# A change to a kernel

A Trainium2 kernel in raw Bass. Each change is traced through the code before it is run; then its result is given, and at the end why.

## The inputs

From the reference program:

~~~python
D_MODEL = 1024
BATCH = 1
SEQ = 512
DEPTH = 2
D_MIX = D_MODEL
MLA_HEADS = 4
MLA_NOPE = 128
MLA_ROPE = 64
MLA_V = 128
MLA_Q_RANK = 256
MLA_KV_RANK = 128
MLA_WIDTH = MLA_HEADS * MLA_V
ROPE_BASE = 10000.0
Q_BLOCK = 128
RWKV_WIDTH = D_MIX - MLA_WIDTH
RWKV_HEAD = 64
RWKV_HEADS = RWKV_WIDTH // RWKV_HEAD
DECAY_LORA = 64
AAA_LORA = 64
GATE_LORA = 128
GN_EPS = 64e-5
D_FF = 2816
CONV_W = 3
EPS = 1e-6
MLA_SIZES = (MLA_Q_RANK, MLA_KV_RANK, MLA_ROPE)
RWKV_SIZES = (RWKV_WIDTH, RWKV_WIDTH, RWKV_WIDTH, DECAY_LORA, DECAY_LORA, AAA_LORA, AAA_LORA, GATE_LORA)
MLA_IN = MLA_Q_RANK + MLA_KV_RANK + MLA_ROPE
RWKV_IN = 3 * RWKV_WIDTH + 2 * DECAY_LORA + 2 * AAA_LORA + GATE_LORA
D_IN = MLA_IN + RWKV_IN
kernel_name = 'hybrid_mla_rwkv7_convffn_adaln_encoder'
~~~

The reference program's inputs, by name, type and shape:

~~~text
x: float32 [1, 512, 1024]
c: float32 [1, 1024]
positions: int32 [1, 512]
ada_w: float32 [2, 1024, 6144]
ada_b: float32 [2, 6144]
w_in: float32 [2, 1024, 2368]
mla_q_norm: float32 [2, 256]
mla_w_uq: float32 [2, 256, 768]
mla_kv_norm: float32 [2, 128]
mla_w_ukv: float32 [2, 128, 1024]
mla_out_norm: float32 [2, 512]
rwkv_mu: float32 [2, 2, 1920]
rwkv_w0: float32 [2, 2, 512]
rwkv_w2: float32 [2, 2, 64, 512]
rwkv_a0: float32 [2, 2, 512]
rwkv_a2: float32 [2, 2, 64, 512]
rwkv_g2: float32 [2, 128, 512]
rwkv_k_k: float32 [2, 512]
rwkv_k_a: float32 [2, 512]
rwkv_r_k: float32 [2, 8, 64]
rwkv_gn_g: float32 [2, 512]
rwkv_gn_b: float32 [2, 512]
w_out: float32 [2, 1024, 1024]
ffn_w_up: float32 [2, 1024, 5632]
ffn_conv_w: float32 [2, 3, 2816]
ffn_conv_b: float32 [2, 2816]
ffn_w_down: float32 [2, 2816, 1024]
final_norm: float32 [1024]
~~~

## The kernel

This version passes the check below. Parts that the changes do not touch are left out, as marked.

~~~python
import numpy as np
import concourse.bass as bass
from concourse import mybir
from contextlib import ExitStack
F32 = mybir.dt.float32
F32R = mybir.dt.float32r
I32 = mybir.dt.int32
ALU = mybir.AluOpType
ACT = mybir.ActivationFunctionType
AX = mybir.AxisListType
P = 128
DM, SEQ, DEPTH = 1024, 512, 2
KD = DM // P
# ... lines 14 to 19 left out
NCH = SEQ // C
# ... lines 21 to 42 left out
K_ID, K_ONE, K_BD, K_SWAP, K_CEN, K_GM, K_SCAN, K_FREQ, K_SIGN, K_EPS, K_GNEPS, K_KKEPS, K_HEAD, K_GAIN = (
# ... lines 44 to 47 left out
        self.sem, self.names, self.turn = sem, names, 0
        self.index = {n: i for i, n in enumerate(names)}
        assert len(self.index) == len(names)
    def one(self, name):
        assert self.names[self.turn % len(self.names)] == name, (name, self.names[self.turn % len(self.names)])
        self.turn += 1
        return 1
    def at(self, name, rnd):
        return (rnd + 1) * len(self.names) + (self.index[name] + 1)
    def before(self, name, rnd):
        return rnd * len(self.names) + (self.index[name] + 1)
def trunk(nc, x, c, pos, cst, prm, tiles, mlp, ada, mlaw, lora, out):
    ctx = ExitStack()
    with ctx:
# ... lines 62 to 67 left out
        def steps(name, names):
            return Steps(ctx.enter_context(nc.semaphore(name)), names)
# ... lines 70 to 81 left out
        X = sb("x_res", KD * SEQ)
        Y, Y_R = two_names("y_mix", KD * SEQ)
        CST = sb("constants", NCST)
# ... lines 85 to 89 left out
        SQ = sb("squares", 2 * SEQ)
# ... lines 91 to 97 left out
        PS = [ctx.enter_context(nc.psum_tensor(f"bank{i}", [P, 512], F32)) for i in range(3)]
# ... lines 99 to 102 left out
        xk = lambda k: X[:, k * SEQ:(k + 1) * SEQ]
        yk = lambda k: Y[:, k * SEQ:(k + 1) * SEQ]
        at = lambda t, b: t[:, bass.ds(b * SEQ, SEQ)]
        col = lambda t, i: t[:, bass.ds(i, 1)] if not isinstance(i, int) else t[:, i:i + 1]
        ident = CST[:, K_ID:K_ID + P]
        ones = CST[:, K_ONE:K_ONE + P]
# ... lines 109 to 120 left out
        sq = [SQ[:, i * SEQ:(i + 1) * SEQ] for i in range(2)]
# ... lines 122 to 124 left out
        H = WORK[:, 0:KD * SEQ]
        hk = lambda k: H[:, k * SEQ:(k + 1) * SEQ]
# ... lines 127 to 147 left out
        QPR, QPE = sq
# ... lines 149 to 153 left out
        SQ_STAT = sq + [LAT[:, 2, :]]
# ... lines 155 to 181 left out
        YS, YQ = sq
# ... lines 183 to 202 left out
        pos_in, c_in = sem("pos_in"), sem("c_in")
        mla_in, lora_in, out_done = sem("mla_in"), sem("lora_in"), sem("out_done")
        cact_done, mod_kept = sem("cact_done"), sem("mod_kept")
        x_ready = steps("x_ready", [f"x{k}" for k in range(KD)])
        tile_done = steps("tile_done", [f"t{k}" for k in range(3)])
        ada_done = steps("ada_done", ["a0", "a1"])
# ... lines 209 to 214 stand in the diff
        spl_q = steps("spl_q", [f"t{k}" for k in range(3)])
        y_a = steps("y_a", [f"y{k}" for k in range(KD)])
        y_v = steps("y_v", [f"y{k}" for k in range(KD)])
        msp_a = steps("msp_a", ["h0", "h1"])
        msp_q = steps("msp_q", ["l0"])
        msp_v = steps("msp_v", ["l1"])
# ... lines 221 to 227 left out
        sta_p = steps("sta_p", ["s0", "s1", "s2", "perm"] + [f"s{i}" for i in range(3, 7)])
# ... lines 229 to 233 left out
        att_p = ["qA", "qB", "qp", "kA", "kB", "v0", "v1", "perm"]
        for i in range(10):
            if i < 8:
                att_p.append(f"sc{i}")
# ... lines 238 to 241 left out
            if i >= 2:
                att_p.append(f"tr{i - 2}")
                att_a.append(f"pt{i - 2}")
            if i >= 8:
                att_p.append(f"pv{i - 8}")
        att_v += ["o0", "o1"]
        att_a, att_v, att_p = steps("att_a", att_a), steps("att_v", att_v), steps("att_p", att_p)
        on_a = steps("on_a", [f"sq{i}" for i in range(4)] + ["ln", "rs"])
        on_p = steps("on_p", [f"s{i}" for i in range(4)])
        on_v = steps("on_v", [f"y{i}" for i in range(4)])
        D2, H2 = range(2), range(2)
        ear_p = steps("ear_p", ["W0", "W1", "A0", "A1"])
# ... lines 254 to 258 left out
        bon_v, bon_p = steps("bon_v", ["kbs", "kbr", "bon"]), steps("bon_p", ["BON"])
        tri_p, tri_a = steps("tri_p", ["B0", "B1"]), steps("tri_a", [f"B{d}{e}" for d in D2 for e in D2])
# ... lines 261 to 263 left out
        lev_p = steps("lev_p", ["X0", "X1", "T0", "T1", "Z0", "Z1"])
        lev_a = steps("lev_a", ["X0", "X1", "D0", "D1", "T0", "T1", "Z0", "Z1"])
        sc_p = steps("sc_p", ["G0", "K0", "G1", "L0", "K1"] + [n for s in range(NCH) for n in ([f"R{s}"] if s else []) + [f"SA{s}"]
# ... lines 267 to 270 left out
        tl_p, tl_a = steps("tl_p", ["cen", "GV", "gate"]), steps("tl_a", ["y", "sq", "cp", "ln", "rs"])
        tl_v = steps("tl_v", ["g1", "g2", "gt"])
        lane_v = sem("lane_v")
        up_p = steps("up_p", ["g0", "v0", "g1", "v1"])
        up_a = steps("up_a", ["cv0", "th0", "cv1", "th1"])
        up_v = steps("up_v", [f"{n}{q}" for q in range(2) for n in ("c1", "c2", "s", "a")])
        dnw_p = steps("dnw_p", ["w"])
        down_p = steps("down_p", [f"m{m}" for m in range(KD)])
# ... lines 279 to 281 left out
        def credit(eng, mine):
            for s in mine:
                eng.sem_inc(s.sem, len(s.names))
        block = ctx.enter_context(nc.Block())
        @block.sync
        def _(sp):
# ... lines 288 to 298 left out
            def load_tile(l, t):
                sp.wait_ge(tile_done.sem, l * NTILE + t + (3 + 1))
# ... lines 301 to 312 left out
            for l in range(DEPTH):
# ... lines 314 to 330 left out
                sp.wait_ge(att_p.sem, att_p.before("v1", l * 2))
                sp.dma_start(MW, mlaw[l, 0]).then_inc(mla_in, 16)
                for b in range(RB):
                    for i in range(3 if b < RB - 1 else 0):
                        sp.wait_ge(tile_done.sem, l * NTILE + b * 3 + (7 + i + 4))
# ... lines 336 to 344 left out
                for hp in range(HEADS // 2):
                    if hp:
                        sp.wait_ge(att_p.sem, att_p.before("v1", l * 2 + hp))
# ... lines 348 to 352 left out
                sp.wait_ge(att_p.sem, att_p.at("pv1", l * 2 + 1))
# ... lines 354 to 368 left out
                def slot_split(u):
                    sp.wait_ge(msp_q.sem, msp_q.at("l0", u + l * NMLP))
# ... lines 371 to 403 left out
                sp.wait_ge(ring_in[s], 16 * (DEPTH * NTILE // 3 + 1))
            for u in range(2):
                sp.wait_ge(ada_in[u], 16 * (24 * (DEPTH - 1) + 4))
            for k in range(KD):
                sp.wait_ge(x_ready.sem, x_ready.at(f"x{k}", 2 * DEPTH + 1))
                sp.dma_start(out[k], xk(k)).then_inc(out_done, 16)
# ... lines 410 to 416 stand in the diff
                mm(out, w_hi, x_hi, start=start, stop=False)
                mm(out, w_hi, x_lo, start=False, stop=False)
                return mm(out, w_lo, x_hi, start=False, stop=stop)
            def own(s, ins, name):
                ins.then_inc(s.sem, s.one(name))
            def rwkv_early(it, b, i):
                n, x = (("W", XW), ("A", XA))[i]
                for d in D2:
# ... lines 425 to 429 left out
                    own(ear_p, mm(PS[EARLY_BANK(it)[d]][:, :], l_rw[rows, b, i, :], mix(x)[rows, :], start=True, stop=True), f"{n}{d}")
            def rwkv_triangle(it, d):
# ... lines 432 to 434 left out
                for c in range(NCH):
                    if c == 0 and d == 1 and it % RB:
                        pe.wait_ge(tri_a.sem, tri_a.at("B01", it))
                    for q in range(2):
                        for e in range(2):
                            rows = slice(64 * e, 64 * e + 64)
                            z = ZR[it % 2][d][rows, c, :, :].rearrange("p a t -> p (a t)")
                            last = mm(PS[TRI_BANK(it, d)[e]][32 * q:32 * q + 32, c * C:(c + 1) * C],
                                      BK[it % 2][d][rows, c, 0, 32 * q:32 * q + 32], z[:, 32 * q:32 * q + 64], start=True, stop=True)
                own(tri_p, last, f"B{d}")
            def rwkv_bonus(it):
# ... lines 446 to 449 left out
                own(bon_p, mm(PS[5][:, :], head_ones, KDD[0], start=True, stop=True), "BON")
            def keep_clock(it, stage, count):
                pe.wait_ge(inv_v.sem, inv_v.at(stage, it))
                for _ in range(count):
                    mm(PS[1][:, :], ident, scan_mask, start=True, stop=True)
            def level_turn(it):
                pe.wait_ge(inv_v.sem, inv_v.at("out", it))
                for d in D2:
                    for m in range(16 * d, 16 * d + 16):
                        last = pe.transpose(PS[LEVEL_BANK(it) + d][0:32, (m % 16) * 32:(m % 16) * 32 + 32], XD[0:32, m, :], ident[0:32, 0:32])
                    own(lev_p, last, f"X{d}")
            def level_low(it):
                pe.wait_ge(lev_a.sem, lev_a.at("X1", it))
                for i in range(16):
                    for d in D2:
                        m = 16 * d + i
                        ins = mm(PS[LEVEL_BANK(it) + d][64 * d + 32:64 * d + 64, i * 32:i * 32 + 32], LB[0:32, m, 32:64], X0T[0:32, m, :],
                                 start=True, stop=True)
                        if i == 15:
                            own(lev_p, ins, f"T{d}")
            def level_join(it):
                pe.wait_ge(lev_a.sem, lev_a.at("T1", it))
                for d in D2:
                    for c in range(NCH):
                        for e in range(2):
                            m = mi(d, e, c)
                            ins = mm(PS[LEVEL_BANK(it) + e][64 * e:64 * e + 32, (d * NCH + c) * 32:(d * NCH + c) * 32 + 32], X0T[32:64, m, :],
                                     XD[32:64, m, :], start=True, stop=True)
                            if d == 1 and c == NCH - 1:
                                own(lev_p, ins, f"Z{e}")
# ... lines 480 to 487 left out
            def out_norm_sums(l):
                for i in range(4):
                    pe.wait_ge(on_a.sem, on_a.at(f"sq{i}", l))
                    mm(PS[1][:, :], ones, ON_SQ[i], start=(i == 0), stop=(i == 3)).then_inc(on_p.sem, on_p.one(f"s{i}"))
# ... lines 492 to 494 left out
            def scan_gram(it, s):
# ... lines 496 to 501 left out
                for d in D2:
                    for h in range(2):
                        for e in range(2):
                            rows, half = slice(64 * e, 64 * e + 64), slice(64 * h, 64 * h + 64)
                            last = mm(PS[3 + e][half, d * P:(d + 1) * P], BK[p][d][rows, s, h, :], ZR[p][d][rows, s, :, :].rearrange("p a t -> p (a t)"),
                                      start=True, stop=True)
                own(sc_p, last, f"G{s}")
            def scan_tokens(it, b, s):
# ... lines 510 to 519 left out
                own(sc_p, pe.transpose(PS[7][:, 3 * P:4 * P], VBR[p][:, C * s:C * s + P], ident), f"K{s}")
            def scan_values(it, s):
                pe.wait_ge(sc_v.sem, sc_v.at(f"G{s}", it))
                pe.wait_ge(sc_a.sem, sc_a.at(f"T{s}", it))
                for d, e in pairs:
                    last = mm(corner(PS[0], d, e), GR[s % 3][:, e, d, 0:C], TV[s % 2][:, 1, d, e * C:(e + 1) * C],
                              start=(d == 0), stop=(s == 0), skip_group_check=True)
                own(sc_p, last, f"L{s}")
# ... lines 528 to 530 left out
            def scan_state(it, s):
                cur = SM[s % 2]
                pe.wait_ge(sc_v.sem, sc_v.at(f"S{s - 1}", it))
                for d, e in pairs:
                    rows = slice(64 * e, 64 * e + 64)
                    last = mm(corner(PS[0], d, e), ZR[it % 2][d][rows, s, 0, :], cur[rows, d, :], start=False, stop=True, skip_group_check=True)
                own(sc_p, last, f"R{s}")
                for d, e in pairs:
                    rows = slice(64 * e, 64 * e + 64)
                    mm(PS[2][rows, natural(s, d)], cur[rows, d, :], ZR[it % 2][d][rows, s, 1, :], start=False, stop=False, skip_group_check=True)
                if s < NCH - 1:
                    for e in range(2):
                        rows = slice(64 * e, 64 * e + 64)
                        mm(PS[1][rows, 2 * P:3 * P], ident[rows, 64 * e:64 * e + 64], cur[rows].rearrange("p d v -> p (d v)"), start=True,
                           stop=False, skip_group_check=True)
            def scan_solve(it, s):
# ... lines 547 to 550 left out
                for d, e in pairs:
                    rows = slice(64 * e, 64 * e + 64)
                    last = mm(corner(PS[1], d, e), XT[it % 2][rows, d, s, :], RHS[rows, d, :], start=(s in (0, NCH - 1) and d == 0), stop=True,
                              skip_group_check=True)
                own(sc_p, last, f"SA{s}")
            def scan_update(it, s):
                pe.wait_ge(sc_a.sem, sc_a.at(f"SA{s}", it))
                t = TV[s % 2]
                if s < NCH - 1:
                    for d, e in pairs:
                        last = mm(corner(PS[1][:, 2 * P:3 * P], d, e), t[:, 0, d, e * C:(e + 1) * C], t[:, 1, d, e * C:(e + 1) * C],
                                  start=False, stop=True, skip_group_check=True)
                    own(sc_p, last, f"S{s}")
# ... lines 564 to 567 left out
                for d, e in pairs:
                    last = mm(PS[2][64 * e:64 * e + 64, natural(s, d)], t[:, 1, d, e * C:(e + 1) * C], GR[s % 3][:, e, d, C:2 * C],
                              start=(s == 0 and d == 0), stop=(s == NCH - 1), skip_group_check=True)
                return last
            def tail_centre(it):
                pe.wait_ge(tl_a.sem, tl_a.at("y", it))
                pe.wait_ge(tl_v.sem, tl_v.before("gt", it))
                own(tl_p, mm(PS[5][:, :], centre, YS, start=True, stop=True), "cen")
            def tail_variance(it):
                pe.wait_ge(tl_a.sem, tl_a.at("sq", it))
                own(tl_p, mm(PS[6][:, :], head_ones, YQ, start=True, stop=True), "GV")
            def tail_gate(it, b):
                pe.wait_ge(tl_a.sem, tl_a.at("ln", it))
                own(tl_p, mm(PS[6][:, :], l_rw[:, b, 2, :], mix(XG), start=True, stop=True), "gate")
            def rwkv_round(l, cur, nxt):
# ... lines 583 to 620 left out
                own(sc_p, last, "Y")
# ... lines 622 to 631 left out
                    if cur == 0:
                        pe.wait_ge(on_a.sem, on_a.at("ln", l))
                    else:
                        keep_clock(new, "join", 3)
                    level_turn(new)
                    level_rest(new, nxt, early)
# ... lines 638 to 643 stand in the diff
            def products(t, bank, hi, lo, first, last):
                for k in range(first, last):
                    ins = mm3(PS[bank][:, :], ring_h[t % 3][:, k, :], ring_l[t % 3][:, k, :], hi(k), lo(k), k == 0, k == KD - 1)
                if last == KD:
                    ins.then_inc(tile_done.sem, tile_done.one(f"t{t % 3}"))
            def project(l, t, bank, part):
                pe.wait_ge(spl_q.sem, l * NTILE + t + (1 + 3))
# ... lines 651 to 653 left out
            def out_start(l, m, first, last):
                if first == 0:
                    pe.wait_ge(spl_q.sem, l * NTILE + NPROJ + m + (1 + 3))
                pe.wait_ge(y_v.sem, y_v.at(f"y{last - 1}", l))
                products(NPROJ + m, OUT_BANK[m], yhk, ylk, first, last)
            for l in range(DEPTH):
                if l == 0:
                    norm_sums(0)
                pe.wait_ge(spl_q.sem, l * NTILE + 2 + 3)
                for k in range(KD):
                    pe.wait_ge(nrm_v.sem, nrm_v.at(f"l{k}", 2 * l))
                    for t in range(2):
                        last = mm3(PS[t][:, :], ring_h[t][:, k, :], ring_l[t][:, k, :], hhk(k), hlk(k), k == 0, k == KD - 1)
                        if k == KD - 1:
                            last.then_inc(tile_done.sem, tile_done.one(f"t{t}"))
                for t in range(2, 7):
                    project(l, t, t, lambda k: None)
                for i in range(3):
                    pe.wait_ge(sta_a.sem, sta_a.at(f"sq{i}", l))
                    mm(PS[i // 2][:, :], ones, SQ_STAT[i], start=(i != 1), stop=(i != 0)).then_inc(sta_p.sem, sta_p.one(f"s{i}"))
                pe.wait_ge(in_a.sem, in_a.at("raw3", l))
                mm(PS[2][:, :], swap, RAW[:, 3, :], start=True, stop=True).then_inc(sta_p.sem, sta_p.one("perm"))
                first = l * RB
                for b in range(RB):
                    for i in range(3):
# ... lines 679 to 686 left out
                        pe.wait_ge(spl_q.sem, l * NTILE + b * 3 + (t + 1 + 3))
# ... lines 688 to 691 left out
                        last.then_inc(tile_done.sem, tile_done.one(f"t{t % 3}"))
                    pe.wait_ge(sta_a.sem, sta_a.at(f"sq{3 + b}", l))
                    if b == 2:
                        pe.wait_ge(sta_v.sem, sta_v.at("kp2", l))
                    mm(PS[b][:, :], head_ones, sq[b % 2], start=True, stop=True).then_inc(sta_p.sem, sta_p.one(f"s{3 + b}"))
                def weighted(e, first_kb, last_kb):
                    for kb in range(first_kb, last_kb):
                        last = mm(PS[(4, 2)[e]][:, :], VT_A[:, kb, e * P:(e + 1) * P], PTb[e][:, kb, :], start=(kb == 0), stop=(kb == 3))
                    return last
                for hp in range(HEADS // 2):
# ... lines 702 to 709 left out
                    for j, name in enumerate(("qA", "qB", "qp")):
# ... lines 711 to 714 left out
                        for k in range(2):
                            last = mm(PS[j][:, :], wq[:, k, j * P:(j + 1) * P], LAT[:, k, :], start=(k == 0), stop=(k == 1))
                        last.then_inc(att_p.sem, att_p.one(name))
# ... lines 718 to 723 left out
                    for j, name in enumerate(("kA", "kB")):
                        mm(PS[3 + j][:, :], wkv[:, j * P:(j + 1) * P], LAT[:, 2, :], start=True,
                           stop=True).then_inc(att_p.sem, att_p.one(name))
                    for j in range(2):
                        for u in range(2):
                            tb = 2 * j + u
                            last = mm(PS[5 + j][:, u * 256:(u + 1) * 256], LAT[:, 2, tb * P:(tb + 1) * P], wkv[:, 256:512],
                                      start=True, stop=True)
                        last.then_inc(att_p.sem, att_p.one(f"v{j}"))
                    pe.wait_ge(att_a.sem, att_a.at("qp", it))
                    mm(PS[7][:, :], swap, QPR, start=True, stop=True).then_inc(att_p.sem, att_p.one("perm"))
# ... lines 735 to 741 left out
                    for i in range(10):
                        if i < 8:
# ... lines 744 to 747 left out
                            mm(bank[:, :], QN[:, e, qb * P:(qb + 1) * P], KN[:, e, :], start=True, stop=False)
                            mm(bank[:, :], QPE[:, qb * P:(qb + 1) * P], KPE[e], start=False,
                               stop=True).then_inc(att_p.sem, att_p.one(f"sc{i}"))
                        if i >= 2:
# ... lines 752 to 757 left out
                            last.then_inc(att_p.sem, att_p.one(f"tr{j}"))
# ... lines 759 to 773 left out
                        if i == 8:
                            weighted(0, 2, 4).then_inc(att_p.sem, att_p.one("pv0"))
                    pe.wait_ge(att_a.sem, att_a.at("pt7", it))
                    if hp == 0:
                        weighted(1, 0, 4).then_inc(att_p.sem, att_p.one("pv1"))
                    else:
# ... lines 780 to 786 left out
                        weighted(1, 3, 4).then_inc(att_p.sem, att_p.one("pv1"))
# ... lines 788 to 805 left out
                for m in range(2, KD):
                    pe.wait_ge(spl_q.sem, l * NTILE + NPROJ + m + (1 + 3))
# ... lines 808 to 810 left out
                    norm_sum(2 * l + 1, m - 2)
                for k in (KD - 2, KD - 1):
                    norm_sum(2 * l + 1, k)
                def up_tile(i, q):
                    pe.wait_ge(up_v.sem, up_v.before(f"a{q}", l * (NF // 2) + i))
                    for half, part in enumerate((msp_q, msp_v)):
# ... lines 817 to 820 left out
                        last.then_inc(up_p.sem, up_p.one(f"{'gv'[half]}{q}"))
                pe.wait_ge(up_v.sem, up_v.before("a0", l * (NF // 2)))
                pe.wait_ge(msp_q.sem, msp_q.at("l0", l * NMLP))
                pe.wait_ge(msp_v.sem, msp_v.at("l1", l * NMLP))
                for k in range(KD):
                    pe.wait_ge(nrm_v.sem, nrm_v.at(f"l{k}", 2 * l + 1))
                    for half in range(2):
                        last = mm3(PS[half][:, :], MW_H[0][:, half, k, :], MW_L[0][:, half, k, :], hhk(k), hlk(k), k == 0, k == KD - 1)
                        if k == KD - 1:
                            last.then_inc(up_p.sem, up_p.one(f"{'gv'[half]}0"))
# ... lines 831 to 834 left out
                def down_tile(w, q, first, final):
                    for j, part in enumerate((msp_q, msp_v)):
                        pe.wait_ge(part.sem, part.at(f"l{j}", w + (l * NMLP + NUP)))
                        pe.wait_ge(act_v.sem, act_v.at(f"l{j}", w + l * NDN))
                        for m in range(KD):
                            if first and j == 0 and m == 4:
                                pe.wait_ge(up_v.sem, up_v.at("a1", (l + 1) * (NF // 2) - 1))
                            last = mm3(PS[DN_BANK[m]][:, :], MW_H[q][:, j, m, :], MW_L[q][:, j, m, :], ACT_H[q][:, j, :], act_lo(w, j),
# ... lines 843 to 850 stand in the diff
                down_tile(0, 0, True, False)
                down_tile(1, 1, False, False)
                with pe.Fori(1, NDN // 2) as i:
                    for q in range(2):
# ... lines 855 to 861 stand in the diff
            F = act.activation
            act.wait_ge(c_in, 16)
            F(TANH_C, CACT, ACT.Tanh, scale=0.5).then_inc(pro_a.sem, pro_a.one("tanh"))
            act.wait_ge(const_in, 16)
            act.wait_ge(x_in, 16)
            def trig():
# ... lines 868 to 874 left out
                F(ring_h[t % 3], ring[t % 3], ACT.Identity).then_inc(spl_a.sem, spl_a.one(f"t{t % 3}"))
            def split_half(q, half):
                F(MW_H[q][:, half], MW_IN[q][:, half], ACT.Identity).then_inc(msp_a.sem, msp_a.one(f"h{half}"))
            def split_mlp(l, pair, q):
                act.wait_ge(mlp_in[q], (l * (NMLP // 2 + 1 - q) + pair + 1) * 16)
                for half in range(2):
# ... lines 881 to 886 stand in the diff
            def norm(n, h=True, first=0, last_but_one=lambda: None, second_half=lambda: None, before_rows=lambda: None):
                if n and n % 2 == 0:
                    logs_next()
                for k in range(first, KD):
                    if k == KD - 1:
                        last_but_one()
                    square(n, k)
# ... lines 894 to 900 stand in the diff
                if h is False:
                    return
                before_rows()
                for k in range(KD):
                    act.wait_ge(nrm_v.sem, nrm_v.at(f"t{k}", n))
                    F(hhk(k), hk(k), ACT.Identity, bias=MOD[:, h + k:h + k + 1]).then_inc(nrm_a.sem, nrm_a.one(f"h{k}"))
            def own(s, ins, name):
                ins.then_inc(s.sem, s.one(name))
            def early_decay(it, b):
                act.wait_ge(bon_p.sem, bon_p.before("BON", it))
                for d in D2:
                    act.wait_ge(ear_p.sem, ear_p.at(f"W{d}", it))
                    own(ear_a, F(LW[d], facing(PS[EARLY_BANK(it)[d]][:, :], d), ACT.Tanh, bias=col(DR, b + DRV["w0h"] + 4 * d), scale=0.5), f"W{d}")
            def early_shift(it):
                for d in D2:
                    act.wait_ge(ear_a.sem, ear_a.at(f"W{d}", it))
                    own(ear_a, F(LW[d], LW[d], ACT.Identity, bias=ones[:, 0:1]), f"l{d}")
            def early_rate(it, b):
                for d in D2:
                    act.wait_ge(ear_p.sem, ear_p.at(f"A{d}", it))
# ... lines 921 to 930 left out
            def backward_values(it, b):
                act.wait_ge(sc_p.sem, sc_p.before(f"K{NCH - 1}", max(it - 1, 0)))
# ... lines 933 to 935 left out
            def triangle(it, d):
                act.wait_ge(tri_p.sem, tri_p.at(f"B{d}", it))
# ... lines 938 to 956 left out
            def level_turn(it):
                for d in D2:
                    act.wait_ge(lev_p.sem, lev_p.at(f"X{d}", it))
                    own(lev_a, F(X0T[0:32, 16 * d:16 * d + 16, :], sixteen(PS[LEVEL_BANK(it) + d][0:32, :]), ACT.Identity), f"X{d}")
            def level_low(it):
                for d in D2:
                    act.wait_ge(lev_p.sem, lev_p.at(f"T{d}", it))
                    own(lev_a, F(X0T[32:64, 16 * d:16 * d + 16, :], sixteen(PS[LEVEL_BANK(it) + d][64 * d + 32:64 * d + 64, :]), ACT.Identity), f"T{d}")
            def level_join(it):
                for e in range(2):
                    act.wait_ge(lev_p.sem, lev_p.at(f"Z{e}", it))
# ... lines 968 to 978 left out
            def scan_ring(it, s):
                act.wait_ge(sc_p.sem, sc_p.at(f"K{s}", it))
                own(sc_a, F(TV[s % 2].rearrange("p u d x -> p (u d x)"), PS[7][:, :], ACT.Identity), f"T{s}")
            def scan_state(it, s):
                act.wait_ge(sc_p.sem, sc_p.at(f"R{s}" if s else "L0", it))
                own(sc_a, F(RHS.rearrange("p d v -> p (d v)"), PS[0][:, 0:P], ACT.Identity), f"R{s}")
            def scan_solve(it, s):
                act.wait_ge(sc_p.sem, sc_p.at(f"SA{s}", it))
# ... lines 987 to 990 left out
            def tail_take(it):
                act.wait_ge(sc_p.sem, sc_p.at("Y", it))
                act.wait_ge(tl_p.sem, tl_p.before("cen", it))
                own(tl_a, F(YS, PS[2][:, :], ACT.Identity), "y")
            def tail_square(it):
                logs_next()
                act.wait_ge(tl_p.sem, tl_p.at("cen", it))
                own(tl_a, F(YQ, PS[5][:, :], ACT.Square), "sq")
# ... lines 999 to 1001 left out
            def tail_log(it):
                act.wait_ge(tl_p.sem, tl_p.at("GV", it))
# ... lines 1004 to 1065 left out
            def out_norm_square(l, i):
# ... lines 1067 to 1069 left out
                F(ON_SQ[i], yk(i), ACT.Square).then_inc(on_a.sem, on_a.one(f"sq{i}"))
            def out_norm_log(l):
                act.wait_ge(on_p.sem, on_p.at("s3", l))
# ... lines 1073 to 1078 left out
            for l in range(DEPTH):
# ... lines 1080 to 1089 left out
                for j in range(4):
                    split_tile(l, j + 2)
                    act.wait_ge(tile_done.sem, l * NTILE + (j + 1 + 3))
                    F(RAW[:, j, :], PS[j][:, :], ACT.Identity).then_inc(in_a.sem, in_a.one(f"raw{j}"))
                for i in range(3):
                    act.wait_ge(in_a.sem, in_a.at(f"raw{i}", l))
                    F(SQ_STAT[i], RAW[:, i, :], ACT.Square).then_inc(sta_a.sem, sta_a.one(f"sq{i}"))
                if l == 0:
                    trig()
                for j, name in enumerate(("xw", "xa", "xg")):
                    split_tile(l, j + 6)
                    act.wait_ge(tile_done.sem, l * NTILE + (4 + j + 1 + 3))
# ... lines 1102 to 1108 left out
                for i in range(2):
                    act.wait_ge(sta_p.sem, sta_p.at(f"s{i + 1}", l))
# ... lines 1111 to 1115 left out
                def kk_log(b):
                    act.wait_ge(sta_p.sem, sta_p.at(f"s{3 + b}", l))
# ... lines 1118 to 1123 left out
                for b in range(RB):
                    for i, name in enumerate("rkv"):
# ... lines 1126 to 1129 left out
                        if i == 2:
                            act.wait_ge(sta_v.sem, sta_v.at(f"kk{b}", l))
                            act.wait_ge(sta_p.sem, sta_p.at(f"s{1 + b}" if b >= 2 else "s1", l))
                            F(sq[b % 2], mix(KK0 + b), ACT.Square).then_inc(sta_a.sem, sta_a.one(f"sq{3 + b}"))
                        act.wait_ge(tile_done.sem, l * NTILE + b * 3 + (7 + i + 1 + 3))
# ... lines 1135 to 1154 left out
                for hp in range(HEADS // 2):
                    it = l * 2 + hp
                    act.wait_ge(att_p.sem, att_p.before("pv1", it))
                    for j, (name, dst) in enumerate((("qA", QN[:, 0, :]), ("qB", QN[:, 1, :]), ("qp", QPR))):
                        act.wait_ge(att_p.sem, att_p.at(name, it))
                        F(dst, PS[j][:, :], ACT.Identity, scale=SCALE).then_inc(att_a.sem, att_a.one(name))
                    for j, name in enumerate(("kA", "kB")):
                        act.wait_ge(att_p.sem, att_p.at(name, it))
                        F(KN[:, j, :], PS[3 + j][:, :], ACT.Identity).then_inc(att_a.sem, att_a.one(name))
                    for j in range(2):
                        act.wait_ge(att_p.sem, att_p.at(f"v{j}", it))
# ... lines 1166 to 1174 left out
                    for i in range(10):
                        if i < 8:
                            act.wait_ge(att_v.sem, att_v.at(f"nm{i}", it))
                            if i >= 3:
                                act.wait_ge(att_p.sem, att_p.at(f"tr{i - 3}", it))
                            F(PB[i % 3], PS[(0, 1, 7)[i % 3]][:, :], ACT.Exp, bias=nmax[:, i:i + 1],
                              accum_out=rsum[:, i:i + 1]).then_inc(att_a.sem, att_a.one(f"ex{i}"))
                        if i >= 2:
                            j = i - 2
                            e, qb = divmod(j, 4)
                            act.wait_ge(att_p.sem, att_p.at(f"tr{j}", it))
# ... lines 1186 to 1229 left out
                def first_half():
                    act.wait_ge(tile_done.sem, (l + 1) * NTILE + 3)
# ... lines 1232 to 1238 left out
                def up_tile(i, q, acts_too):
                    it = l * (NF // 2) + i
                    if q == 0:
                        act.wait_ge(up_p.sem, up_p.before("v1", it))
                        split_mlp(l, i, 1)
                    else:
                        act.wait_ge(up_p.sem, up_p.at("v0", it))
                        split_mlp(l, i + 1, 0)
                    act.wait_ge(up_p.sem, up_p.at(f"g{q}", it))
# ... lines 1248 to 1261 left out
                act.wait_ge(up_p.sem, up_p.at("v1", (l + 1) * (NF // 2) - 1))
                split_mlp(l, NUP // 2, 1)
                act.wait_ge(up_v.sem, up_v.at("a1", (l + 1) * (NF // 2) - 1))
                with act.Fori(1, NDN // 2) as i:
                    for q in range(2):
                        act.wait_ge(dnw_p.sem, dnw_p.at("w", l * (NDN - 1) + i * 2 + (q - 2)))
                        split_acts(i * 2 + q, q)
                        split_mlp(l, i + NUP // 2, q)
                act.wait_ge(dnw_p.sem, dnw_p.at("w", l * (NDN - 1) + NDN - 3))
# ... lines 1271 to 1274 left out
        def _(dve):
            credit(dve, [x_ready, ada_done, pro_v, nrm_v, lay_v, in_v, rkv_v, sta_v, att_v, on_v, pre_v, bon_v, inv_v, sc_v, tl_v, up_v, y_v, msp_v, act_v])
# ... lines 1277 to 1281 left out
            STT(CACT, TANH_C, 1.0, CACT, ALU.add, ALU.mult).then_inc(cact_done, 1)
            dve.wait_ge(cact_done, 1)
            def ada_cols(j, rnd, slots=ADA):
                if not (isinstance(rnd, int) and rnd == 0):
                    dve.wait_ge(mod_kept, rnd)
                for u in range(2):
                    if slots is ADA:
                        dve.wait_ge(ada_in[u], (rnd - 19) * 16)
                    dve.tensor_tensor_reduce(out=slots[u], in0=slots[u], in1=CACT, scale=0.5, scalar=0.0, op0=ALU.mult,
                                             op1=ALU.add, accum_out=dots[:, u:u + 1]).then_inc(ada_done.sem, ada_done.one(f"a{u}"))
# ... lines 1292 to 1303 left out
            def angles():
# ... lines 1305 to 1319 left out
                for dst, quarter in ((sin, 0.0), (cos, 0.25)):
# ... lines 1321 to 1326 left out
                    if quarter:
                        TSC(dst, dst, float(np.pi / 2), limit, ALU.add, ALU.min).then_inc(pro_v.sem, pro_v.one("s14"))
# ... lines 1329 to 1334 left out
            def lanes_ready():
                dve.memset(XL[:, :], 0.0).then_inc(lane_v, 1)
                dve.wait_ge(lane_v, 1)
                dve.tensor_copy(XL[:, :].rearrange("p (a x) -> p a x", x=33)[:, :, 0], ones[:, 0:32]).then_inc(lane_v, 1)
# ... lines 1339 to 1348 left out
            def queries(it, b, d):
                Z, R = ZR[it % 2][d][:, :, 0, :], ZR[it % 2][d][:, :, 1, :]
# ... lines 1351 to 1359 left out
            def removals(it, b, d):
                B = BK[it % 2][d][:, :, 0, :]
# ... lines 1362 to 1375 left out
            def bonus_end(it, b):
                dve.wait_ge(bon_p.sem, bon_p.at("BON", it))
# ... lines 1378 to 1408 left out
            def inverse_16_first(it):
# ... lines 1410 to 1412 left out
                own(inv_v, dve.tensor_reduce(LT[:, 0:64], LTMP[:, 0:512].rearrange("p (x j) -> p x j", j=8), AX.X, ALU.add), "t8")
# ... lines 1414 to 1418 left out
            def inverse_16_end(it):
                dve.wait_ge(inv_v.sem, inv_v.at("n8", it))
                own(inv_v, dve.tensor_reduce(square(XL, 8, 8, 8), cube(512, 8, 8, 8), AX.X, ALU.add), "x8")
# ... lines 1422 to 1429 left out
            def inverse_32_mid(it):
                dve.wait_ge(inv_v.sem, inv_v.at("m16", it))
                own(inv_v, dve.tensor_reduce(t16, cube(0, 8, 16, 16), AX.X, ALU.add), "t16")
# ... lines 1433 to 1438 left out
            def inverse_32_end(it):
                for h in range(2):
                    dve.wait_ge(inv_v.sem, inv_v.at(f"n16{h}", it))
                    own(inv_v, dve.tensor_reduce(square(XL, 16 + 8 * h, 8, 8), cube(512 * h, 8, 8, 8 + 8 * h), AX.X, ALU.add), f"x16{h}")
                dve.wait_ge(inv_v.sem, inv_v.at("x161", it))
                own(inv_v, dve.tensor_copy(square(XL, 272, 8, 16, lower), square(XL, 16, 8, 16, upper)), "join")
            def inverse_out(it):
                dve.wait_ge(lev_p.sem, lev_p.before("Z1", it))
# ... lines 1447 to 1454 left out
            def scan_ring(it, s):
                dve.wait_ge(sc_p.sem, sc_p.at(f"G{s}", it))
                own(sc_v, TTT(GR[s % 3].rearrange("p e d x -> p e (d x)"), PAIR[:, :, 0:256], gmask.unsqueeze(1).to_broadcast([P, 2, 256]), ALU.mult),
                    f"G{s}")
            def scan_state(it, s):
                dve.wait_ge(sc_p.sem, sc_p.at(f"S{s}", it))
                own(sc_v, TTT(SM[(s + 1) % 2], PS[1][:, 2 * P:3 * P].rearrange("p (d v) -> p d v", d=2),
                              EM[it % 2][:, :, s].unsqueeze(2).to_broadcast([P, 2, C]), ALU.mult), f"S{s}")
            def tail_norm(it, b):
                dve.wait_ge(tl_p.sem, tl_p.at("gate", it))
# ... lines 1465 to 1467 left out
                own(tl_v, STT(YQ, YQ, col(PR, b + PRM["gn_b"]), yk(4 + b), ALU.add, ALU.add), "g2")
# ... lines 1469 to 1473 left out
            def rwkv_round(l, cur, nxt):
# ... lines 1475 to 1524 left out
                if build:
                    scan_ring(new, 0)
                    if early:
                        dve.wait_ge(sc_p.sem, sc_p.at("Y", it))
# ... lines 1529 to 1549 left out
            def norm_rows(n, sc, sh):
                def rest(k):
                    dve.wait_ge(nrm_a.sem, nrm_a.at(f"h{k}", n))
                    STT(hlk(k), hk(k), MOD[:, sh + k:sh + k + 1], plain(hhk(k)), ALU.add, ALU.subtract).then_inc(
                        nrm_v.sem, nrm_v.one(f"l{k}"))
                dve.wait_ge(nrm_a.sem, nrm_a.at("rstd", n))
                for k in range(KD):
                    STT(hk(k), xk(k), MOD[:, sc + k:sc + k + 1], rs[1], ALU.mult, ALU.mult).then_inc(nrm_v.sem, nrm_v.one(f"t{k}"))
# ... lines 1558 to 1563 left out
            def shift(bank, dst, j, s, a, b, rnd):
                STT(dst[:, 1:SEQ], PS[bank][:, 0:SEQ - 1], col(PR, j + PRM["mu0"]), dst[:, 1:SEQ], ALU.mult, ALU.add).then_inc(s.sem, s.one(a))
                dve.wait_ge(s.sem, s.at(a, rnd))
                return STT(dst[:, 0:SEQ - 1], PS[bank][:, 1:SEQ], col(PR, j + PRM["mu1"]), dst[:, 0:SEQ - 1], ALU.mult, ALU.add)
# ... lines 1568 to 1570 left out
            def layer_params(l):
# ... lines 1572 to 1575 left out
                lay(TTT(MOD[:, 0:16], MODR[:, 0:16], PR[:, 0:16], ALU.add), "modA", l)
                lay(TSC(MOD[:, 8:16], MOD[:, 8:16], 1.0, None, ALU.add), "modA1", l)
                lay(TSC(dcol("w0h", 16), pcol("w0", 16), 0.5, None, ALU.mult), "w0h", l)
                lay(TSC(dcol("ka_h", 4), pcol("k_a", 4), 0.5, None, ALU.mult), "kah", l)
                lay(TSC(dcol("ka_c", 4), pcol("k_a", 4), -0.5, 1.0, ALU.mult, ALU.add), "kac", l)
                lay(TSC(dcol("r_kh", 4), pcol("r_k", 4), 0.5, None, ALU.mult), "rkh", l)
                lay(TTT(dcol("mu_c", 15), pcol("mu0", 15), pcol("mu1", 15), ALU.add), "mu01", l)
                lay(TSC(dcol("mu_c", 15), dcol("mu_c", 15), -1.0, 1.0, ALU.mult, ALU.add), "muc", l)
            for l in range(DEPTH):
# ... lines 1585 to 1600 left out
                TSC(mix(XG), mix(XG), 1.0, 0.5, ALU.add, ALU.mult).then_inc(in_v.sem, in_v.one("sxg"))
# ... lines 1602 to 1605 left out
                dve.wait_ge(sta_p.sem, sta_p.at("perm", l))
# ... lines 1607 to 1609 left out
                TTT(EARLY1, EARLY1, EARLY2, ALU.add).then_inc(sta_v.sem, sta_v.one("kp3"))
# ... lines 1611 to 1649 left out
                for hp in range(HEADS // 2):
# ... lines 1651 to 1654 left out
                    dve.wait_ge(att_p.sem, att_p.at("perm", it))
# ... lines 1656 to 1659 left out
                    TTT(QPE, KT1, KT2, ALU.add).then_inc(att_v.sem, att_v.one("rp3"))
                    for i in range(10):
                        if i < 8:
                            dve.wait_ge(att_p.sem, att_p.at(f"sc{i}", it))
# ... lines 1664 to 1702 left out
                    def output(e):
                        dve.wait_ge(att_p.sem, att_p.at(f"pv{e}", it))
# ... lines 1705 to 1725 left out
                lay(TTT(MOD[:, 16:40], MODR[:, 16:40], PR[:, 16:40], ALU.add), "modB", l)
                lay(TSC(MOD[:, 32:40], MOD[:, 32:40], 1.0, None, ALU.add), "modB1", l)
# ... lines 1728 to 1731 left out
                for m in range(KD):
                    dve.wait_ge(tile_done.sem, l * NTILE + (NPROJ + m + 1 + 3))
                    STT(xk(m), PS[OUT_BANK[m % 4]][:, :], MOD[:, 16 + m:17 + m], xk(m), ALU.mult, ALU.add).then_inc(x_ready.sem, x_ready.one(f"x{m}"))
# ... lines 1735 to 1741 left out
                def up_tile(i, first, q, ada_from, acts_too):
# ... lines 1743 to 1745 left out
                    STT(CV[q][:, 1:SEQ], PS[2 * q][:, 0:SEQ - 1], col(PR, i * 2 + (PRM["conv_w"] + 2 * first + q)),
                        CV[q][:, 1:SEQ], ALU.mult, ALU.add).then_inc(up_v.sem, up_v.one(f"c1{q}"))
                    dve.wait_ge(up_v.sem, up_v.at(f"c1{q}", it))
                    STT(CV[q][:, 0:SEQ - 1], PS[2 * q][:, 1:SEQ], col(PR, i * 2 + (PRM["conv_w"] + 2 * NF + 2 * first + q)),
                        CV[q][:, 0:SEQ - 1], ALU.mult, ALU.add).then_inc(up_v.sem, up_v.one(f"c2{q}"))
# ... lines 1751 to 1755 left out
                    STT(TH[q], TH[q], 1.0, CV[q], ALU.add, ALU.mult).then_inc(up_v.sem, up_v.one(f"s{q}"))
                    dve.wait_ge(up_v.sem, up_v.at(f"s{q}", it))
                    dve.wait_ge(up_p.sem, up_p.at(f"v{q}", it))
# ... lines 1759 to 1771 left out
                lay(TTT(MOD[:, 40:48], MODR[:, 40:48], PR[:, 40:48], ALU.add), "modC", l)
# ... lines 1773 to 1791 left out
                for m in range(KD):
                    dve.wait_ge(down_p.sem, down_p.at(f"m{m}", l))
                    STT(xk(m), PS[DN_BANK[m]][:, :], MOD[:, 40 + m:41 + m], xk(m), ALU.mult, ALU.add).then_inc(
                        x_ready.sem, x_ready.one(f"x{m}"))
            dve.wait_ge(nrm_a.sem, nrm_a.at("rstd", 2 * DEPTH))
            for k in range(KD):
                STT(xk(k), xk(k), CST[:, K_GAIN + k:K_GAIN + k + 1], rs[1], ALU.mult, ALU.mult).then_inc(
# ... lines 1799 to 1805 stand in the diff
                pool.tensor_tensor(ring_l[s], ring[s], plain(ring_h[s]), ALU.subtract).then_inc(spl_q.sem, spl_q.one(f"t{s}"))
            def rest_mlp(n, q):
                pool.wait_ge(msp_a.sem, msp_a.at("h0", n))
                pool.tensor_tensor(MW_L[q][:, 0], MW_IN[q][:, 0], plain(MW_H[q][:, 0]), ALU.subtract).then_inc(
                    msp_q.sem, msp_q.one("l0"))
            for l in range(DEPTH):
                with pool.Fori(0, (NPROJ + 2) // 3) as i:
                    for t in range(3):
                        rest_tile(t, l * NTILE + i * 3 + t)
                pool.wait_ge(att_p.sem, att_p.at("pv1", l * 2 + 1))
                settle(pool, "pool")
                for t in range(NPROJ + 2, NTILE):
                    rest_tile(t, l * NTILE + t)
                rest_mlp(l * NMLP, 0)
# ... lines 1820 to 1825 stand in the diff
def _columns(v):
    return np.ascontiguousarray(v.reshape(-1, P).T)
def _constants():
    cst = np.zeros((P, NCST), np.float32)
    i = np.arange(P)
    cst[:, K_ID:K_ID + P] = np.eye(P)
# ... lines 1832 to 1902 left out
~~~

## The check

Each version is built for the chip and then run in the instruction-level simulator with its race detector on. The run must end, and the outputs must be finite and agree with the reference within bounds. A version can fail by a data race, a semaphore race, a deadlock, NaN or inf, wrong values, a read of memory that it has not written, or a refusal by the build. The simulator fills memory that was never written with NaN and refuses most reads of bytes that still belong to an earlier tile. The race detector takes semaphore waits and drains, with what follows from them, as order. Queue order serves between TensorE's matmuls and transposes, except in the row-tile case below; on another engine it does not order a compute instruction's write after an earlier compute instruction's read, whatever the distance. It also counts as data races, when nothing orders them, two engines on one PSUM bank and 32-partition quadrant, reads included; two matmuls from different row tiles of one tiling mode into one bank and quadrant; and two Pool instructions in which different Q7 cores both read or both write the same 16 partitions, the cores being counted from each operand's start partition. A wait on an engine's compute instruction covers its earlier compute instructions. Most reads of SBUF or PSUM bytes last written under another tensor's name are refused, padding included.

## Change 1, to the kernel above

~~~diff
--- before.py
+++ after.py
@@ -209,6 +209,7 @@
         pro_v = steps("pro_v", [f"s{i}" for i in range(17)])
         pro_a = steps("pro_a", ["tanh", "sin", "cos"])
         nrm_a = steps("nrm_a", [f"sq{k}" for k in range(KD)] + ["ln", "rstd"] + [f"h{k}" for k in range(KD)])
+        end_p, end_q = steps("end_p", ["s01", "s23", "s4", "s5", "s6", "s7"]), steps("end_q", ["s01", "s23"])
         nrm_p = steps("nrm_p", [f"sum{k}" for k in range(KD)])
         nrm_v = steps("nrm_v", ["t0"] + [n for k in range(1, KD) for n in (f"t{k}", f"l{k - 1}")] + [f"l{KD - 1}"])
         spl_a = steps("spl_a", [f"t{k}" for k in range(3)])
@@ -410,7 +411,7 @@
             sp.wait_ge(out_done, 16 * KD)
         @block.tensor
         def _(pe):
-            credit(pe, [tile_done, nrm_p, sta_p, att_p, on_p, ear_p, bon_p, tri_p, lev_p, sc_p, tl_p, up_p, dnw_p, down_p])
+            credit(pe, [tile_done, nrm_p, end_p, sta_p, att_p, on_p, ear_p, bon_p, tri_p, lev_p, sc_p, tl_p, up_p, dnw_p, down_p])
             mm = pe.matmul
             pe.wait_ge(const_in, 16)
             def mm3(out, w_hi, w_lo, x_hi, x_lo, start, stop):
@@ -638,6 +639,13 @@
             def norm_sum(n, k):
                 pe.wait_ge(nrm_a.sem, nrm_a.at(f"sq{k}", n))
                 mm(PS[7][:, :], ones, sq[k % 2], start=(k == 0), stop=(k == KD - 1)).then_inc(nrm_p.sem, nrm_p.one(f"sum{k}"))
+            def end_sum(l, name):
+                k = int(name[-1])
+                if len(name) > 2:
+                    pe.wait_ge(end_q.sem, end_q.at(name, l))
+                else:
+                    pe.wait_ge(nrm_a.sem, nrm_a.at(f"sq{k}", 2 * l + 2))
+                mm(PS[7][:, :], ones, hk(int(name[1])), start=(name == "s01"), stop=(name == "s7")).then_inc(end_p.sem, end_p.one(name))
             def norm_sums(n):
                 for k in range(KD):
                     norm_sum(n, k)
@@ -843,8 +851,8 @@
                                        first and j == 0, final and j == 1)
                             if final and j == 1:
                                 last.then_inc(down_p.sem, down_p.one(f"m{m}"))
-                                if m >= 3:
-                                    norm_sum(2 * l + 2, m - 3)
+                                if m >= KD - 3:
+                                    end_sum(l, ("s01", "s23", "s4")[m - KD + 3])
                     if not final:
                         last.then_inc(dnw_p.sem, dnw_p.one("w"))
                 act_lo = lambda w, j: MIX_R[:, bass.ds(w * (2 * SEQ) + j * SEQ, SEQ)]
@@ -855,7 +863,7 @@
                         down_tile(i * 2 + q, q, False, False)
                 down_tile(NDN - 1, 0, False, True)
                 for k in range(KD - 3, KD):
-                    norm_sum(2 * l + 2, k)
+                    end_sum(l, f"s{k}")
         @block.scalar
         def _(act):
             credit(act, [pro_a, nrm_a, in_a, rkv_a, sta_a, att_a, on_a, ear_a, pre_a, vr_a, tri_a, inv_a, lev_a, sc_a, tl_a, up_a, spl_a, y_a, msp_a, act_a])
@@ -881,6 +889,9 @@
                     split_half(q, half)
             def square(n, k):
                 act.wait_ge(x_ready.sem, x_ready.at(f"x{k}", n))
+                if n and n % 2 == 0:
+                    F(hk(k), xk(k), ACT.Square).then_inc(nrm_a.sem, nrm_a.one(f"sq{k}"))
+                    return
                 if k >= 2:
                     act.wait_ge(nrm_p.sem, nrm_p.at(f"sum{k - 2}", n))
                 F(sq[k % 2], xk(k), ACT.Square).then_inc(nrm_a.sem, nrm_a.one(f"sq{k}"))
@@ -894,7 +905,10 @@
                     if k == first and (n == 0 or n % 2):
                         logs_next()
                 second_half()
-                act.wait_ge(nrm_p.sem, nrm_p.at(f"sum{KD - 1}", n))
+                if n and n % 2 == 0:
+                    act.wait_ge(end_p.sem, end_p.at("s7", n // 2 - 1))
+                else:
+                    act.wait_ge(nrm_p.sem, nrm_p.at(f"sum{KD - 1}", n))
                 F(rs[0], PS[7][:, :], ACT.Ln, bias=k_eps, scale=1.0 / DM).then_inc(nrm_a.sem, nrm_a.one("ln"))
                 act.wait_ge(nrm_a.sem, nrm_a.at("ln", n))
                 F(rs[1], rs[0], ACT.Exp, scale=-0.5).then_inc(nrm_a.sem, nrm_a.one("rstd"))
@@ -1799,7 +1813,7 @@
                     x_ready.sem, x_ready.one(f"x{k}"))
         @block.gpsimd
         def _(pool):
-            credit(pool, [spl_q, msp_q])
+            credit(pool, [spl_q, msp_q, end_q])
             def rest_tile(t, n):
                 s = t % 3
                 pool.wait_ge(spl_a.sem, n + (1 + 3))
@@ -1820,6 +1834,9 @@
                 with pool.Fori(0, NMLP // 2) as i:
                     for q in range(2):
                         rest_mlp(l * NMLP + i * 2 + (1 + q), 1 - q)
+                for k in (0, 2):
+                    pool.wait_ge(nrm_a.sem, nrm_a.at(f"sq{k + 1}", 2 * l + 2))
+                    pool.tensor_tensor(hk(k), hk(k), hk(k + 1), ALU.add).then_inc(end_q.sem, end_q.one(f"s{k}{k + 1}"))
 def _blocks(w, starts, width=P):
     rows = w.shape[0]
     return np.stack([w[:, s:s + width].reshape(rows // P, P, width).transpose(1, 0, 2) for s in starts])
~~~

### Trace

1. Hunks in order.
 - Semaphores: adds `end_p` (6 names: s01, s23, s4, s5, s6, s7) and `end_q` (2 names). `nrm_p` keeps its 8 names.
 - PE credit: `end_p` is credited with 6.
 - PE: a new `end_sum(l, name)` multiplies `ones` by `hk(int(name[1]))` into PS[7] and increments `end_p`.
 - PE `down_tile`: in the final half, m = 5, 6, 7 issue s01, s23, s4 in place of `norm_sum(2*l+2, m-3)`.
 - PE after `down_tile(NDN - 1, ...)`: s5, s6, s7 replace three `norm_sum(2*l+2, k)`.
 - ACT `square`: for even n > 0 it writes `hk(k)` and returns without a wait on `nrm_p`.
 - ACT `norm`: for even n > 0 it waits on `end_p` s7 at round n//2 - 1, otherwise on `nrm_p`.
 - Pool: `end_q` is credited with 2. After the MLP loop come two in-place adds, hk(0)+hk(1) and hk(2)+hk(3).

2. Names and operands of the new sum. `int(name[-1])` gives 1, 3, 4, 5, 6, 7 and `int(name[1])` gives 0, 2, 4, 5, 6, 7. The pair sums wait on `end_q.at(name, l)`, the singles on `nrm_a.at(sq{k}, 2l+2)`. `start` is set on s01 and `stop` on s7. The issue order s01, s23, s4, s5, s6, s7 is the order of `end_p`, so the assertion in `one` holds. All six terms cover the eight squares.

3. `end_p` and `end_q` values. For l = 0, `end_p` starts at 6 and s7 takes it to 12; ACT waits for `at("s7", 0)` = 6 + 6 = 12. For l = 1 (n = 4) it waits for 18 and the count reaches 18. `end_q` starts at 2: s01 at l = 0 asks 3, s23 asks 4, and pool supplies them; l = 1 asks 5 and 6. These counts are consistent.

4. Does the end sum hang at n = 2? At m = 5, PE waits for s01, which needs sq0 and sq1. They need x0 and x1, which come from `down_p` m0 and m1, already issued. At m = 7, s4 needs x4 from m4, also issued. Pool reaches its adds once its MLP rests are done, and those feed the very last `down_tile`. No cycle shows here.

5. Pool operands. The adds use SBUF fp32 for both inputs and the output, with no PSUM; this is legal for GpSimd. Each Q7 core works on its own 16 partitions, and input and output start at the same partition. The pool wait on `sq{k+1}` covers the earlier square on ACT as well. The later writer of `hk(k)` is DVE's `STT(hk(k), xk(k), ...)`. It follows `nrm_a` rstd, which follows `end_p` s7 and hence PE's reads and pool's writes. H lives in WORK; whether another name of WORK is still live during the down phase is in left-out lines, so that stays undecided.

6. PSUM bank 7. The old code issued its first bank-7 sum at m = 3 and the new one issues it at m = 5, so it starts no earlier in the PE stream. ACT's Ln reads PS[7] after s7. Nothing is lost there.

7. Which waits still count rounds of `nrm_p`? The removed calls were all of `norm_sum(2*l+2, k)`: m - 3 for m = 3..7 gave k = 0..4, and the tail gave k = 5..7. So `nrm_p` no longer receives its eight increments for n = 2 or n = 4. The remaining producers are `norm_sums(0)` and `norm_sum(2*l+1, ...)` for l = 0, 1, so rounds n = 0, 1, 3.

8. Do the consumers' values account for that? `at(name, rnd)` is `(rnd + 1) * 8 + index + 1`, with the true round number and nothing subtracted. By hand:
 - Credit: 8.
 - n = 0 adds 8, giving 16. ACT's `at("sum7", 0)` = 16. Met.
 - n = 1 adds 8, giving 24. `at("sum7", 1)` = 24. Met.
 - n = 2 adds nothing, so it stays at 24. ACT takes the `end_p` branch. Met.
 - n = 3: `square(3, 2)` waits for `at("sum0", 3)` = 32 + 1 = 33. PE has issued at most sum0 and sum1, so the count is 26.

9. Could ACT be called with another number at the second norm of layer 1? The same n feeds `x_ready.at(f"x{k}", n)`, `nrm_a.at(f"sq{k}", n)` on PE with 2l+1, and `nrm_v.at(..., 2 * l + 1)`. Those semaphores still advance in every round, so n must be 3. The call line on ACT is left out, yet a renumbered n would break those waits, and the diff changes no such call.

10. Could `norm` skip the wait in `square` through `first`? Even so, its own line `act.wait_ge(nrm_p.sem, nrm_p.at(f"sum{KD - 1}", n))` asks for 40 at n = 3. All eight sums of that round would take the count only to 24 + 8 = 32, so the wait can never be met.

11. What follows the stall? ACT blocks at sq2 of n = 3. PE's `norm_sum(3, 2)` waits for `nrm_a.at("sq2", 3)`, which ACT will not issue. DVE then waits for rstd, and SP waits for the later `x_ready`. All engines stop.

12. Weighing. The certain fault is a count one round (8) short on `nrm_p` from n = 3 onward, on every schedule, in layer 1's second norm. The only earlier candidate is an alias of WORK against the new hk writes at n = 2, and no printed line shows one. The forecast is a deadlock.

Verdict before the run: it deadlocks (chance of passing: 3 in 100).

### Result

The version deadlocked.

~~~text
DeadlockException: Deadlock detected!
simulate(): machine quiescent with 26 timeline(s) still parked — deadlock:
  core 0 I-12456: parked on SemWait { wait: SyncWait { sync_type: semaphore, id: 125, ant_name: Some("tile_done"), wait_mode: sem_ge_imm, wait_value: Some(55), wait_reg: None }, receive_overhead_ns: 7 }
  core 0 I-12833: parked on SemWait { wait: SyncWait { sync_type: semaphore, id: 134, ant_name: Some("spl_a"), wait_mode: sem_ge_imm, wait_value: Some(56), wait_reg: None }, receive_overhead_ns: 35 }
[cut]
~~~

## Trying a fix

Steps 7 to 11 found it. `tile_done` 55 is likely layer 1's output tile m = 5: PE stops in `norm_sum(3, 2)` after m = 4. `spl_a` 56 is likely the next tile. The message is cut; both `nrm_p` waits need the count of rounds actually summed.

~~~diff
--- before.py
+++ after.py
@@ -894,5 +894,5 @@
                     return
                 if k >= 2:
-                    act.wait_ge(nrm_p.sem, nrm_p.at(f"sum{k - 2}", n))
+                    act.wait_ge(nrm_p.sem, nrm_p.at(f"sum{k - 2}", (n + 1) // 2))
                 F(sq[k % 2], xk(k), ACT.Square).then_inc(nrm_a.sem, nrm_a.one(f"sq{k}"))
             def norm(n, h=True, first=0, last_but_one=lambda: None, second_half=lambda: None, before_rows=lambda: None):
@@ -909,5 +909,5 @@
                     act.wait_ge(end_p.sem, end_p.at("s7", n // 2 - 1))
                 else:
-                    act.wait_ge(nrm_p.sem, nrm_p.at(f"sum{KD - 1}", n))
+                    act.wait_ge(nrm_p.sem, nrm_p.at(f"sum{KD - 1}", (n + 1) // 2))
                 F(rs[0], PS[7][:, :], ACT.Ln, bias=k_eps, scale=1.0 / DM).then_inc(nrm_a.sem, nrm_a.one("ln"))
                 act.wait_ge(nrm_a.sem, nrm_a.at("ln", n))
~~~

Norms 0, 1 and 3 now use rounds 0, 1 and 2 of `nrm_p`. At n = 3 the waits ask for 25 to 30 in `square` and 32 in `norm`, which PE supplies. Every printed `nrm_p` wait is mended. A left-out wait could still use the old number, and norm 4 has not yet run. The new sums at n = 2 ran before the stall without a reported race, so a pass is likely. Chance of passing: 84 in 100.

The patched version passed the check.

The run confirms that the renumbered waits are met at norms 0, 1 and 3 and that norm 4, which waits on `end_p`, ends as well; no further fault shows in the simulator; the patched version was not run on a chip. The patch cures the fault and gives up no part of the change. The readings of 55 and 56 rest on `NTILE` and `NPROJ`, which are left out. PE could instead have supplied the eight counts that each moved round withholds from `nrm_p`; that was not tried.

## Why change 1 failed

A target built by `at` is right only if every earlier round of that semaphore was fully incremented; the rule is the code's own arithmetic. Before the change every norm put its eight sums on `nrm_p`, so the norm number n was also the round number. A chip would hang too (not run), since the Trainium skill's page on debugging hangs lists an unsatisfiable semaphore wait as a cause.

The trace in hindsight. Step 8 decided it, and its recount holds, as does step 10's. Step 11 errs in "DVE then waits for rstd": PE stops before tile m = 5, so DVE's `x_ready` loop stays at its `tile_done` wait for that tile, ahead of any rstd wait. In the same step, "SP waits for the later `x_ready`" is not established: the only printed `x_ready` wait on SP is the output loop's, after all of SP's loads, and no printed line or message shows that SP had got that far. Step 9 inferred n = 3 from partner semaphores because the call is left out; the patched version, which passes with `(n + 1) // 2`, bears it out. Step 5's doubt about aliases of WORK is settled for the simulator by that pass, since the patch leaves those writes alone.

To carry over. When some rounds of a counted semaphore move to another one, recompute every remaining wait that takes a round number, by hand, for the first round after a skipped one.
